# A change to a kernel

A Trainium2 kernel in Tile. Each change is traced through the code before it is run; then its result is given, and at the end why.

## The inputs

From the reference program:

~~~python
D_MODEL = 1024
BATCH = 1
SEQ = 256
DEPTH = 2
N_MIXERS = 2
N_RET = (DEPTH + 1) // 2
N_LRU = DEPTH // 2
RET_HEADS = D_MODEL // 256
RET_DK = 256
RET_DV = 2 * RET_DK
RET_QK_W = RET_HEADS * RET_DK
RET_V_W = RET_HEADS * RET_DV
RET_CHUNK = 128
ROPE_BASE = 10000.0
LRU_WIDTH = 1536
LRU_BLOCK = 256
LRU_BLOCKS = LRU_WIDTH // LRU_BLOCK
LRU_CONV = 4
LRU_C = 8.0
D_FF = ((8 * D_MODEL // 3 + 255) // 256) * 256
NORM_EPS = 1e-6
DEPTH_2 = 1
GRID_W = 64
CTX_LEN = 256
D_SSD = D_MODEL
SSD_HEADDIM = 64
SSD_HEADS = D_SSD // SSD_HEADDIM
SSD_GROUPS = 4
SSD_HEADS_PER_GROUP = SSD_HEADS // SSD_GROUPS
SSD_STATE = 128
CONV_W = 5
CHUNK = 128
CONV_DIM = D_SSD + 2 * SSD_GROUPS * SSD_STATE
D_FOURIER = D_MODEL // 2
FOURIER_GROUPS = 4
FOURIER_CH = D_FOURIER // FOURIER_GROUPS
D_MIX = D_SSD + D_FOURIER
D_PROJ = D_SSD + CONV_DIM + 2 * SSD_HEADS + D_FOURIER
N_EXPERT_GROUPS = 4
EXPERTS_PER_GROUP = 8
N_EXPERTS = N_EXPERT_GROUPS * EXPERTS_PER_GROUP
TOP_K_INNER = 2
def setup_inputs(seed=0):
    out = dict(first_inputs(seed))
    for name, value in second_inputs(seed + 1).items():
        if name != "x":
            out[name + "_2"] = value
    return out
def setup_inputs(seed=0):
    import zlib
    import numpy as np
    out = dict(_drawn_inputs(seed))
    spreads = {}
    factors = {'lru_gate_b': 14.461,
     'ctx_2': 4.232,
     'norm1_2': 2.885,
     'conv_b_2': 8.0,
     'd_skip_2': 200.0,
     'ssd_norm_2': 3.546,
     'b_rg_2': 21.957,
     'b_re_2': 18.345,
     'norm2_2': 3.251}
    for name, (base, spread) in spreads.items():
        noise = np.random.default_rng([zlib.crc32(name.encode()), seed]).standard_normal(out[name].shape)
        drawn = base * np.exp(spread * noise) if base else spread * noise
        out[name] = jnp.asarray(drawn.astype(out[name].dtype))
    for name, factor in factors.items():
        out[name] = (out[name] * factor).astype(out[name].dtype)
    return out
~~~

## The kernel

This version passes the check below. Parts that the changes do not touch are left out, as marked.

~~~python
from contextlib import ExitStack
import numpy as np
import concourse.bass as bass
import concourse.tile as tile
from concourse import mybir
from concourse._compat import with_exitstack
F32 = mybir.dt.float32
F32R = mybir.dt.float32r
I32 = mybir.dt.int32
AF = mybir.ActivationFunctionType
ALU = mybir.AluOpType
AX = mybir.AxisListType
PSUM = bass.MemoryType.PSUM
DRAM = bass.MemoryType.DRAM
D = 1024
# ... lines 16 to 25 left out
        self.at = {}
# ... lines 27 to 30 left out
PP = Cols((
# ... lines 32 to 36 left out
def tok(t):
    return slice(t * 128, t * 128 + 128)
@with_exitstack
def tile_model(ctx: ExitStack, tc: tile.TileContext, A, out, dbg=None):
    nc = tc.nc
    V, S, PE, G, SP = nc.vector, nc.scalar, nc.tensor, nc.gpsimd, nc.sync
    const = ctx.enter_context(tc.tile_pool(name="const", bufs=1))
    chunk = ctx.enter_context(tc.tile_pool(name="chunk", bufs=1))
# ... lines 45 to 47 left out
    psum = ctx.enter_context(tc.tile_pool(name="psum", bufs=4, space=PSUM))
    def show(name, t):
        if dbg is not None and name in dbg:
            SP.dma_start(out=dbg[name], in_=t)
    def wpsum(shape, name="pw"):
        return psum.tile(shape, F32, tag="w", name=name)
    def apsum(name):
        return psum.tile([128, 2, 512], F32, tag="acc", name=name, bufs=2)
    def accs():
        return [apsum(f"acc{t}") for t in range(2)]
    def split(dst, src, low=V):
        S.copy(out=dst[0], in_=src)
# ... lines 60 to 65 left out
        w = [pool.tile(list(src.shape), F32R, tag=n, name=n, bufs=HALVES if pool is chunk else HALVES_MOE) for n in ("hi", "lo")]
# ... lines 67 to 76 left out
                self.raw = pool.tile(list(self.src.shape), F32, tag=tag, name="raw", bufs=bufs)
# ... lines 78 to 85 left out
    def run(steps):
        chunks = [c for c, _ in steps if c is not None]
        at = 0
# ... lines 89 to 98 left out
    def do(f, *a):
        return None, lambda: f(*a)
    def mixed(steps, extras, first=0, every=1):
        out_, extras = [], list(extras)
        for i, s_ in enumerate(steps):
# ... lines 104 to 108 left out
        PE.matmul(o, a[0], b[0], start=first, stop=False)
        PE.matmul(o, a[0], b[1], start=False, stop=False)
        PE.matmul(o, a[1], b[0], start=False, stop=last)
# ... lines 112 to 116 left out
    def by_column(w, c0):
        return Chunk(rows_of(w, 0, D, c0, 256), lambda r: [r[:, :, tok(f)] for f in range(2)])
# ... lines 119 to 123 left out
        ps = wpsum([128, 2, T], "ws")
# ... lines 125 to 128 left out
    def xstat(o, hs, hT, c):
        for i in range(2):
            for j in range(2):
                k = c * 4 + i * 2 + j
                for t in range(2):
                    mm3(o[t], part(hT, ALL, k, tok(t)), part(hs[i], ALL, j), k == 0, k == 7)
    def rows_in(acc, hs, lhs, k0, first, last):
        for t in range(2):
            for i in range(2):
                for n in range(2):
                    mm3(acc[t][:, n], part(lhs, ALL, k0 + i, tok(t)), part(hs[i], ALL, 0, slice(n * 512, n * 512 + 512)),
# ... lines 140 to 154 left out
        V.tensor_scalar(out=i, in0=x.bitcast(I32), scalar1=1, scalar2=None, op0=ALU.arith_shift_right)
        V.tensor_scalar(out=i, in0=i, scalar1=-1.0, scalar2=1597463007.0, op0=ALU.mult, op1=ALU.add)
# ... lines 157 to 162 left out
        S.activation(out=junk, in_=src, func=AF.Square, accum_out=ss)
        ms = small.tile([128, 1], F32, name="ms")
        V.tensor_scalar(out=ms, in0=ss, scalar1=1.0 / D, scalar2=EPS, op0=ALU.mult, op1=ALU.add)
# ... lines 166 to 170 left out
    def flipped(xn, c):
        ps = wpsum([128, 2, T], "pT")
        for j in range(2):
            for t in range(2):
                PE.transpose(ps[:, j, tok(t)], xn[:, t, tok(2 * c + j)], ident)
        return ps
    def normed_flipped():
        xn = bnd.tile([128, 2, D], F32, name="xn", tag="xn")
        o = [apsum("pT").rearrange("p a (b c) -> p (a b) c", b=2) for _ in range(2)]
        for t in range(2):
            r = rstd_of(x[:, t], xn[:, t])
            chain[0] = V.tensor_scalar(out=xn[:, t], in0=x[:, t], scalar1=r, scalar2=RS, op0=ALU.mult, op1=ALU.mult).ins
            for i, ps in enumerate(o):
                for j in range(4):
                    PE.transpose(ps[:, j, tok(t)], xn[:, t, tok(4 * i + j)], ident)
        return o
    def normed_T(gain):
        pT = normed_flipped()
        hT = parts(bnd, [128, 8, T], "hT")
        for d in range(8):
            ps = pT[d // 4][:, d % 4]
            g = col(gain, d)
            S.activation(out=hT[0][:, d], in_=ps, func=AF.Copy, scale=g)
# ... lines 194 to 196 left out
    def modulated(pool, hT, ps, which, d):
# ... lines 198 to 201 left out
        S.copy(out=hT[0][:, d:d + 2], in_=full)
        V.tensor_tensor(out=hT[1][:, d:d + 2], in0=full, in1=hT[0][:, d:d + 2].bitcast(F32), op=ALU.subtract)
# ... lines 204 to 216 left out
    for t in range(2):
        SP.dma_start(out=x[:, t], in_=A["x"][tok(t), :])
    ident = const.tile([128, 128], F32, name="ident")
    SP.dma_start(out=ident, in_=A["ident"])
    pp = const.tile([128, PP.n], F32, name="pp")
    SP.dma_start(out=pp, in_=A["pp"])
    def col(name, i=0, n=1, p=128):
        o, _ = PP.at[name]
        return pp[0:p, o + i:o + i + n]
    ones = const.tile([128, 128], F32, name="ones")
    G.memset(ones, 1.0)
# ... lines 228 to 232 left out
    G.memset(tiny, 1e-34)
    def softplus(pool, v, n, p=128):
        t = [pool.tile([p, n], F32, name=f"sp{i}", bufs=1) for i in range(4)]
        V.scalar_tensor_tensor(out=t[0], in0=v, scalar=-1.0, in1=v, op0=ALU.mult, op1=ALU.max)
        S.activation(out=t[0], in_=t[0], func=AF.Exp, scale=-1.0)
        V.tensor_scalar(out=t[1], in0=t[0], scalar1=1.0, scalar2=None, op0=ALU.add)
        S.activation(out=t[2], in_=t[1], func=AF.Ln)
        V.tensor_scalar(out=t[1], in0=t[1], scalar1=-1.0, scalar2=None, op0=ALU.add)
        V.tensor_scalar(out=t[3], in0=t[1], scalar1=0.0, scalar2=None, op0=ALU.is_equal)
        V.tensor_tensor(out=t[1], in0=t[1], in1=t[3], op=ALU.add)
        V.reciprocal(out=t[1], in_=t[1])
        V.tensor_tensor(out=t[2], in0=t[2], in1=t[3], op=ALU.add)
        V.tensor_tensor(out=t[2], in0=t[2], in1=t[1], op=ALU.mult)
        V.tensor_tensor(out=t[2], in0=t[2], in1=t[0], op=ALU.mult)
        V.scalar_tensor_tensor(out=t[0], in0=v, scalar=0.0, in1=t[2], op0=ALU.max, op1=ALU.add)
        return t[0]
    def parameters():
        with tc.tile_pool(name="par", bufs=1) as p:
# ... lines 251 to 258 left out
            for i, n in enumerate(("c", "cc")):
                th = p.tile([128, 8], F32, name="cth")
                S.activation(out=th, in_=col(n, 0, 8), func=AF.Tanh, scale=0.5)
# ... lines 262 to 270 left out
    def retention(extras):
        P = Phase()
        wi, wo = A["ret_w_in"], A["ret_w_out"]
        st = [{} for _ in range(4)]
        g = {}
        def begin():
# ... lines 277 to 310 left out
        def values(h, c):
            def emit(hs):
                if c == 0:
                    st[h]["o"] = [wpsum([128, 512], "xs") for _ in range(2)]
                xstat(st[h]["o"], hs, g["hT"], c)
                if c:
                    st[h]["v"] = v = g["p"].tile([128, 2, 512], F32, name="v")
                    for t in range(2):
                        S.copy(out=v[:, t], in_=st[h]["o"][t])
                    scores(h)
            return by_row(wi, c * 512, 2 * D + h * 512), emit
        def gate(h, c):
            def emit(hs):
                if c == 0:
                    st[h]["o"] = [wpsum([128, 512], "xs") for _ in range(2)]
                o = st[h]["o"]
                xstat(o, hs, g["hT"], c)
                if c:
                    st[h]["sg"] = sg = g["p"].tile([128, 2, 512], F32, name="sg")
                    for t in range(2):
                        S.activation(out=sg[:, t], in_=o[t], func=AF.Tanh, scale=0.5)
                        V.scalar_tensor_tensor(out=sg[:, t], in0=sg[:, t], scalar=1.0, in1=o[t], op0=ALU.add, op1=ALU.mult)
                    heads_out(h)
            return by_row(wi, c * 512, 4 * D + h * 512), emit
        def heads_out(h):
# ... lines 336 to 340 left out
            for t in range(2):
                o.append(wpsum([128, 512], "o"))
                for i, (a, b) in enumerate(((0, 0),) if t == 0 else ((1, 0), (2, 1))):
# ... lines 344 to 363 left out
        def end():
# ... lines 365 to 367 left out
        for h in range(4):
# ... lines 369 to 371 left out
            steps += [gate(h, 0), gate(h, 1)]
        steps += [wout(2, 0), wout(2, 1), do(turned, 3), wout(3, 0), wout(3, 1)]
        return [do(begin)] + mixed(steps, extras, 4, 2) + [do(end)]
    def ffn(layer, gain, fillers, extras, first, every):
# ... lines 376 to 378 left out
        def begin():
# ... lines 380 to 383 left out
        def gate(j):
            def emit(hs):
                g["g"] = wstat(hs, g["hT"])
            return by_column(wi, j * 256), emit
        def up(j):
            def emit(hs):
# ... lines 390 to 392 left out
                S.activation(out=th, in_=gp, func=AF.Tanh, scale=0.5)
# ... lines 394 to 402 left out
        def end():
            add_normed(g["acc"], g["gain"])
            P.done()
        steps = [gate(0), up(0)]
        for j in range(11):
            if j < 10:
                steps += [gate(j + 1), up(j + 1)]
            steps.append(down(j))
        return [do(begin)] + fillers + mixed(steps, extras, first, every) + [do(end)]
    def lru(fillers, extras):
# ... lines 413 to 415 left out
        def begin():
# ... lines 417 to 420 left out
        def branch(n):
            def emit(hs):
# ... lines 423 to 425 left out
                S.activation(out=sq, in_=yp, func=AF.Square, scale=0.044715 ** 0.5)
                V.scalar_tensor_tensor(out=sq, in0=sq, scalar=1.0, in1=yp, op0=ALU.add, op1=ALU.mult)
                S.activation(out=sq, in_=sq, func=AF.Tanh, scale=0.7978845608028654)
# ... lines 429 to 431 left out
        def conv(n):
            def emit(hs):
# ... lines 434 to 436 left out
                for j in range(2):
                    f = 2 * n + j
                    S.activation(out=uc[:, j], in_=up[:, j], func=AF.Identity, scale=col("lcw", f * 4 + 3), bias=col("lcb", f))
# ... lines 440 to 447 left out
        def gates(n):
            src = rows_of(A["lru_gate_w"][n], 0, 512)
            def emit(hs):
# ... lines 451 to 454 left out
                for q in range(2):
                    ps = wpsum([128, 2, T], "pg")
                    for j in range(2):
                        for k in range(2):
                            mm3(ps[:, j], part(w, ALL, 2 * q + k, tok(j)), part(uT, ALL, k), k == 0, k == 1)
                    t = lp.tile([128, 2, T], F32, name=f"th{q}", bufs=1)
                    for j in range(2):
                        f = q * 12 + 2 * n + j
                        S.activation(out=t[:, j], in_=ps[:, j], func=AF.Tanh, scale=0.5, bias=hgb[:, f:f + 1])
# ... lines 464 to 468 left out
                S.activation(out=a, in_=z, func=AF.Exp, scale=-1.0)
# ... lines 470 to 487 left out
        def end():
# ... lines 489 to 497 left out
        return [do(begin)] + fillers + mixed(steps + [down(5)], extras, 1) + [do(end)]
    mod_d = dram.tile([4, D], F32, name="mod_d")
    smod = const.tile([128, 2, 8], F32, name="smod")
    def mod_columns(c0, n, pool, at):
        g = {}
        def columns(c):
            def emit(hs):
# ... lines 505 to 509 left out
                S.copy(out=g["r"][0:n, c * 256:c * 256 + 256], in_=ps[0:n])
# ... lines 511 to 514 left out
    def mod_sums(c0, n, pool, at):
        g = {}
        def rows(r):
            def emit(hs):
                if r == 0:
                    g["a"] = [pool().tile([128, D], F32, name=f"moda{i}", bufs=1) for i in range(n)]
                for k in range(2):
                    for i, a in enumerate(g["a"]):
# ... lines 523 to 528 left out
        return [rows(r) for r in range(4)] + [do(lambda: at(g["a"]))]
    def shifts1(r):
        ps = wpsum([128, 8, 2], "pm")
        for d in range(8):
            PE.transpose(ps[:, d], r[0:2, tok(d)], ident[0:2, 0:2])
        V.tensor_tensor(out=sb1[:, :, 1], in0=ps.rearrange("p d i -> p i d"), in1=col("bsh", 0, 8).unsqueeze(1).to_broadcast([128, 2, 8]), op=ALU.add)
    def scales1(a):
        ps = wpsum([128, 2, 8, 2], "pm")
        for i in range(2):
            for d in range(8):
                PE.matmul(ps[:, i, d], a[i][:, tok(d)], ones[:, 0:2], start=True, stop=True)
        t = small.tile([128, 2, 8], F32, name="mt", bufs=1)
        V.tensor_tensor(out=t, in0=ps[:, :, :, 0], in1=col("bsc", 0, 8).unsqueeze(1).to_broadcast([128, 2, 8]), op=ALU.add)
        V.scalar_tensor_tensor(out=sb1[:, :, 0], in0=t, scalar=1.0, in1=col("n1", 0, 8).unsqueeze(1).to_broadcast([128, 2, 8]),
                               op0=ALU.add, op1=ALU.mult)
    def router():
        w, b = col("wr", 0, 288).rearrange("p (k e) -> p k e", k=8), col("br", 0, 36)
        ps = wpsum([128, 36], "pm")
        for k in range(8):
            PE.matmul(ps, smod[:, 1, k:k + 1].to_broadcast([128, 128]), w[:, k], start=k == 0, stop=k == 7)
        V.tensor_tensor(out=b, in0=b, in1=ps, op=ALU.add)
        V.scalar_tensor_tensor(out=w, in0=w, scalar=RS, in1=smod[:, 0].unsqueeze(2).to_broadcast([128, 8, 36]), op0=ALU.mult, op1=ALU.mult)
    def kept(v, pool, r):
# ... lines 552 to 560 left out
        if v in (3, 4):
            ps = wpsum([128, 8, 2], "pm")
            for d in range(8):
                PE.matmul(ps[:, d], b[:, tok(d)], ones[0:1, 0:2], start=True, stop=True)
# ... lines 565 to 576 left out
    def conv_silu(pool, ps, f0, dst, **kw):
        v = pool.tile([128, 2, T], F32, name="cv", **kw)
        for j in range(2):
            f = f0 + j
            S.activation(out=v[:, j], in_=ps[:, j], func=AF.Identity, scale=hcw[:, f * 5 + 2:f * 5 + 3], bias=hcb[:, f:f + 1])
# ... lines 582 to 586 left out
        S.activation(out=dst, in_=v, func=AF.Tanh)
        V.scalar_tensor_tensor(out=dst, in0=dst, scalar=1.0, in1=v, op0=ALU.add, op1=ALU.mult)
    def load_wdt(pool):
        raw = pool.tile([128, 8, 32], F32, name="wdtr")
# ... lines 591 to 596 left out
        V.tensor_scalar(out=v, in0=ps[0:32], scalar1=col("dtb", p=32), scalar2=None, op0=ALU.add)
        dt = softplus(pool, v, T, 32)
        V.tensor_scalar(out=v, in0=dt, scalar1=nA, scalar2=None, op0=ALU.mult)
        return dt, v
    def by_token(o, ps, dt, v):
        for t in range(2):
            for i, src in enumerate((dt, v)):
                PE.transpose(ps[:, t, i], src[:, tok(t)], ident[0:32, 0:32])
        S.copy(out=o, in_=ps)
    class Context:
        def begin(self):
# ... lines 608 to 621 left out
            def weights():
                self.w = w = self.cp.tile([128, 2, 2, 16], F32, name="cw")
                ps = wpsum([128, 2, 2, 16], "pc")
                for t in range(2):
                    for d in range(2):
                        for tt in range(2):
                            lhs = self.cum[:, tt, 1, t * 128 + 1:t * 128 + 129] if d == 0 else self.cum[:, tt, 0, tok(t)]
# ... lines 629 to 632 left out
            return [do(load)] + [do(features, c) for c in range(4)] + [do(steps), do(turned), do(weights)]
        def project(self, c):
            def emit(hs):
                self.u[c] = u = self.cp.tile([128, 2, T], F32, name="cu", bufs=2)
                S.copy(out=u, in_=wstat(hs, self.hT))
            return by_column(A["w_in"], D + c * 256), emit
        def after(self, *cs_):
# ... lines 640 to 642 left out
            def turned(c):
                ps = wpsum([128, 2, T], "pT")
                for t in range(2):
                    for j in range(2):
                        PE.transpose(ps[:, t, tok(j)], self.s[c][:, j, tok(t)], ident)
                if c >= 4:
                    S.copy(out=self.btok[:, :, (c - 4) * 256:(c - 3) * 256], in_=ps)
# ... lines 650 to 656 left out
            def states(c):
                ps = wpsum([128, 2, T], "ph")
                for d in range(2):
                    for t in range(2):
                        PE.matmul(ps[:, d], self.btok[:, t, tok(c)], self.xw[c][:, t, d], start=t == 0, stop=t == 1)
                S.copy(out=h0[:, :, c * 256:c * 256 + 256], in_=ps)
# ... lines 663 to 665 left out
            return [do(later, f, c) for c in cs_ for f in (conv, turned, states) if c < 4 or f is not states]
        u, s, xw = {}, {}, {}
    def mixer(then, later):
# ... lines 669 to 671 left out
        def begin():
# ... lines 673 to 675 left out
            pT = normed_flipped()
            g["hT"] = hT = parts(bnd, [128, 8, T], "hT")
            for c in range(4):
                modulated(g["dtp"], hT, pT[c // 2][:, c % 2 * 2:c % 2 * 2 + 2], 0, 2 * c)
# ... lines 680 to 682 left out
            S.copy(out=g["idr"], in_=ident[0:16, 0:16])
# ... lines 684 to 688 left out
            g["dt"] = time_steps(g["dtp"], hT, apsum("dt")[:, 0, 0:T])
        def sums():
            dp, dt = g["dtp"], g["dt"]
            dtda = g["dtda"]
            by_token(dtda, apsum("dtT")[:, 0, 0:128].rearrange("p (t i h) -> p t i h", t=2, i=2), *dt)
            ps = apsum("pa")[:, 0].rearrange("p (d c) -> p d c", d=2)
# ... lines 695 to 699 left out
            S.copy(out=ar, in_=ps[0:16])
            split(g["aT"], ar)
            ps = apsum("pac")[:, 0, 0:64].rearrange("p (t d h) -> p t d h", t=2, d=2)
            for t in range(2):
                for d in range(2):
                    PE.transpose(ps[:, t, d], ar[:, d, tok(t)], ident[0:16, 0:16])
            S.copy(out=g["ac"], in_=ps)
            g["dp"].done()
        def scan_pool():
            m2 = g["m2"] = Q.pool("mix2", 2)
            for i in range(2):
                xs = m2.tile([128, 2, 4, 128], F32, name=f"xs{i}", bufs=1)
                G.memset(xs[:, :, 0:4:2, 64:128], 0.0)
                G.memset(xs[:, :, 1:4:2, 0:64], 0.0)
                g["xs", i] = xs
            g["dftc"] = m2.tile([128, 2, 128], F32, name="dftc", bufs=1)
            SP.dma_start(out=g["dftc"], in_=A["dftc"])
            g["dftl"] = m2.tile([128, 2, 2, T], F32, name="dftl", bufs=1)
            SP.dma_start(out=g["dftl"], in_=A["dftl"])
            g["wf"] = m2.tile([128, 4, 128], F32, name="wf", bufs=1)
            SP.dma_start(out=g["wf"], in_=A["w_four"].rearrange("g c d -> c g d"))
        def states(c):
            def emit(hs):
                g["ps"] = wstat(hs, g["hT"])
                state_conv(c)
            return by_column(w_in, 2 * D + c * 256), emit
        def state_conv(c):
            g["bc", c] = t = g["mp"].tile([128, 2, T], F32, name="bT" if c < 2 else "cT", bufs=1)
            conv_silu(g["mp"], g["ps"], 8 + 2 * c, t, bufs=2)
        def early(c):
            def emit(hs):
                g["ps", c] = wstat(hs, g["hT"])
            return by_column(w_in, 2 * D + c * 256), emit
        def early_conv(c):
            g["ps"] = g["ps", c]
            state_conv(c)
        def channels(c):
            def emit(hs):
                g["xsT", c] = xsT = g["m2"].tile([128, 2, T], F32, name="xsT")
                conv_silu(g["mp"], wstat(hs, g["hT"]), 2 * c, xsT, bufs=2)
            return by_column(w_in, D + c * 256), emit
        def by_tok(c):
            ps = wpsum([128, 2, T], "pT")
            for t in range(2):
                for j in range(2):
                    PE.transpose(ps[:, t, tok(j)], g["xsT", c][:, j, tok(t)], ident)
            pv = ps.rearrange("p t (h q) -> p t h q", q=64)
            xs = g["xs", c % 2]
            S.copy(out=xs[:, :, 0:4:2, 0:64], in_=pv[:, :, 0:4:2])
            S.copy(out=xs[:, :, 1:4:2, 64:128], in_=pv[:, :, 1:4:2])
            bT, cT = g["bc", c // 2][:, c % 2], g["bc", 2 + c // 2][:, c % 2]
            ps = wpsum([128, 2, T], "pcb")
            for t in range(2):
                PE.matmul(ps[:, t], bT[:, tok(t)], cT, start=True, stop=True)
            g["cb"] = g["m2"].tile([128, 2, T], F32, name="cb", bufs=1)
            S.copy(out=g["cb"], in_=ps)
        def gate(c):
            def emit(hs):
                zp = wstat(hs, g["hT"])
                g["sz", c] = s = g["m2"].tile([128, 2, T], F32, name="sz")
                S.activation(out=s, in_=zp, func=AF.Tanh, scale=0.5)
                V.scalar_tensor_tensor(out=s, in0=s, scalar=1.0, in1=zp, op0=ALU.add, op1=ALU.mult)
            return by_column(w_in, c * 256), emit
        def fourier(c):
            def emit(hs):
                g["fT"] = g["m2"].tile([128, 2, T], F32, name="fT", bufs=1)
                S.copy(out=g["fT"], in_=wstat(hs, g["hT"]))
            return by_column(w_in, 3104 + c * 256), emit
        def four_1():
            g["fcs"] = g["m2"].tile([128, 2, 2, 2, 128], F32, name="fcs", bufs=1)
            for j in range(2):
                ps = wpsum([128, 2, T], "pf")
                for t in range(2):
                    PE.matmul(ps[:, t], g["fT"][:, j, tok(t)], g["dftc"], start=True, stop=True)
                S.copy(out=g["fcs"][:, j].rearrange("p t s m -> p t (s m)"), in_=ps)
        def four_2():
            ps = wpsum([128, 2, T], "pf2")
            for j in range(2):
                for n in range(4):
                    PE.matmul(ps[:, j], g["fcs"][:, j, n // 2, n % 2], g["dftl"][:, n // 2, n % 2], start=n == 0, stop=n == 3)
            g["fsp"] = g["m2"].tile([128, 2, T], F32, name="fsp", tag="fT", bufs=1)
            S.copy(out=g["fsp"], in_=ps)
        def four_3(c):
            ps = wpsum([128, 2, T], "pf3")
            for j in range(2):
                PE.matmul(ps[:, j], g["wf"][:, 2 * c + j], g["fsp"][:, j], start=True, stop=True)
            split(part(g["fo"], ALL, slice(2 * c, 2 * c + 2)), ps)
        def scan_in(p):
            m2, mask, ac, dt, cb, c = g["m2"], g["mask"], g["ac"], g["dtda"][:, :, 0], g["cb"], p // 2
            cT = g["bc", 2 + c // 2][:, c % 2]
            par = apsum("par")
            ex = m2.tile([128, 2, T], F32, name="ex")
            g["m", p] = []
            for e in range(2):
# ... lines 794 to 799 stand in the diff
                sg = m2.tile([128, 6, 128], F32, name="sg")
                for o, n, i0, d, t in ((0, 2, 0, 0, 0), (2, 1, 0, 1, 0), (3, 2, 0, 1, 1), (5, 1, 1, 0, 1)):
                    q = slice(i0 * 128, (i0 + n) * 128)
                    mk = mask[:, d, q] if t == d else mask[:, 0, 0:128] if d == 0 else mask[:, 1, 128:256]
                    V.scalar_tensor_tensor(out=sg[:, o:o + n].rearrange("p b c -> p (b c)"), in0=ph[:, d, q],
                                           scalar=ac[:, t, d, h:h + 1], in1=mk, op0=ALU.subtract, op1=ALU.min)
                S.activation(out=sg, in_=sg, func=AF.Exp)
                m = m2.tile([128, 2, T], F32, name="m", bufs=2)
                for t in range(2):
                    o = t * 16 + h
                    V.tensor_scalar(out=m[:, t], in0=sg[:, 3 * t:3 * t + 2].rearrange("p b c -> p (b c)"), scalar1=dt[:, t, o:o + 1],
                                    scalar2=None, op0=ALU.mult)
                    o = (1 - t) * 16 + h
                    V.scalar_tensor_tensor(out=m[:, t, tok(t)], in0=sg[:, 3 * t + 2], scalar=dt[:, t, o:o + 1],
                                           in1=m[:, t, tok(t)], op0=ALU.mult, op1=ALU.add)
                G.tensor_tensor(out=m, in0=m, in1=cb, op=ALU.mult)
                g["m", p].append(m)
            po = wpsum([128, 2, T], "po")
            for d in range(2):
                PE.matmul(po[:, d], h0[:, d, tok(p)], cT, start=True, stop=True)
            V.tensor_tensor(out=ex, in0=ex, in1=po, op=ALU.mult)
            g["exs", p] = exs = m2.tile([128, T], F32, name="exs", bufs=1)
            G.tensor_tensor(out=exs, in0=ex[:, 0], in1=ex[:, 1], op=ALU.add)
        def scan_out(p):
            m2, c, j, yT = g["m2"], p // 2, p % 2, g["yT"]
            py = wpsum([128, T], "py")
            for e in range(2):
                for t in range(2):
                    PE.matmul(py, g["xs", c % 2][:, t, 2 * j + e], g["m", p][e][:, t], start=e == 0 and t == 0, stop=e == 1 and t == 1)
            y = m2.tile([128, T], F32, name="y", bufs=1)
            V.scalar_tensor_tensor(out=y, in0=g["xsT", c][:, j], scalar=col("dsk", p), in1=py, op0=ALU.mult, op1=ALU.add)
            V.tensor_tensor(out=y, in0=y, in1=g["exs", p], op=ALU.add)
            V.scalar_tensor_tensor(out=y, in0=g["sz", c][:, j], scalar=0.5, in1=y, op0=ALU.mult, op1=ALU.mult)
            sq = m2.tile([128, T], F32, name="sq" if p else "sqs", bufs=1)
            S.activation(out=sq, in_=y, func=AF.Square)
            if p == 0:
                g["sqs"] = sq
            else:
                G.tensor_tensor(out=g["sqs"], in0=g["sqs"], in1=sq, op=ALU.add)
            S.activation(out=yT[0][:, p], in_=y, func=AF.Copy, scale=col("sn", p))
            V.scalar_tensor_tensor(out=yT[1][:, p], in0=y, scalar=col("sn", p), in1=yT[0][:, p].bitcast(F32),
                                   op0=ALU.mult, op1=ALU.subtract)
        def scale():
            m2 = g["m2"]
            ps = wpsum([128, 2, 2], "psr")
            for t in range(2):
                PE.matmul(ps[:, t], g["sqs"][:, tok(t)], ones[:, 0:2], start=True, stop=True)
            ms_ = small.tile([128, 2], F32, name="ms2")
            V.tensor_scalar(out=ms_, in0=ps[:, :, 0], scalar1=1.0 / D, scalar2=EPS, op0=ALU.mult, op1=ALU.add)
            g["r"] = r = small.tile([128, 2], F32, name="ry", bufs=1)
            V.tensor_scalar(out=r, in0=rsqrt(ms_, 2), scalar1=RS, scalar2=None, op0=ALU.mult)
            g["g1"] = g1 = m2.tile([128, D], F32, name="g1", tag="dftl", bufs=1)
            SP.dma_start(out=g1, in_=mod_d[0].partition_broadcast(128))
        def rows2():
            later["mod2"] = t = bnd.tile([128, 2, D], F32, name="mod2", tag="hT1")
            for i in range(2):
                SP.dma_start(out=t[:, i], in_=mod_d[2 - i].partition_broadcast(128))
            V.tensor_scalar(out=t[:, 0], in0=t[:, 0], scalar1=RS, scalar2=None, op0=ALU.mult)
        def out_y(c):
            def emit(hs):
                if c == 0:
                    g["accy"] = accs()
                rows_in(g["accy"], hs, g["yT"], 2 * c, c == 0, c == 3)
                if c == 3:
                    mo = bnd.tile([128, 2, D], F32, name="mo", tag="hT0")
                    for t in range(2):
                        V.scalar_tensor_tensor(out=mo[:, t], in0=g["accy"][t].rearrange("p a b -> p (a b)"),
                                               scalar=g["r"][:, t:t + 1], in1=g["g1"], op0=ALU.mult, op1=ALU.mult)
                        V.tensor_tensor(out=x[:, t], in0=x[:, t], in1=mo[:, t], op=ALU.add)
            return wide(w_out, c * 256), emit
        def out_four(c):
            def emit(hs):
                if c == 0:
                    g["accf"] = [[wpsum([128, 512], "accf") for _ in range(2)] for _ in range(2)]
                for t in range(2):
                    for i in range(2):
                        for n in range(2):
                            mm3(g["accf"][t][n], part(g["fo"], ALL, 2 * c + i, tok(t)), part(hs[i], ALL, 0, slice(n * 512, n * 512 + 512)),
                                c == 0 and i == 0, c == 1 and i == 1)
            return wide(w_out, D + c * 256), emit
        def end():
            mo = bnd.tile([128, 2, D], F32, name="mf", tag="hT0")
            for t in range(2):
                for n in range(2):
                    c = slice(n * 512, n * 512 + 512)
                    V.tensor_tensor(out=mo[:, t, c], in0=g["accf"][t][n], in1=g["g1"][:, c], op=ALU.mult)
                    V.tensor_tensor(out=x[:, t, c], in0=x[:, t, c], in1=mo[:, t, c], op=ALU.add)
            Q.done()
            P.done()
        def low(step):
            for i in LOWS:
# ... lines 891 to 903 stand in the diff
            low(cc[i])
        return st_
    def first_max(pool, v, shape, name):
        n = shape[-1]
        m = pool.tile(shape[:-1] + [1], F32, name=f"m_{name}")
        V.tensor_reduce(out=m, in_=v, axis=AX.X, op=ALU.max)
        eq = pool.tile(shape, F32, name=f"eq_{name}")
        desc = col("desc", 8 - n, n).unsqueeze(1)
        V.tensor_tensor(out=eq, in0=v, in1=m.to_broadcast(shape), op=ALU.is_equal)
        V.tensor_tensor(out=eq, in0=eq, in1=desc.to_broadcast(shape), op=ALU.mult)
        f = pool.tile(shape[:-1] + [1], F32, name=f"f_{name}")
        V.tensor_reduce(out=f, in_=eq, axis=AX.X, op=ALU.max)
        V.tensor_tensor(out=eq, in0=eq, in1=f.to_broadcast(shape), op=ALU.is_equal)
        return eq, m
    def route(pool, xT, r, before, rank, gates, M):
        def tl(shape, name):
            return pool.tile(shape, F32, name=name)
        wr = col("wr", 0, 288).rearrange("p (k e) -> p k e", k=8)
        br = col("br", 0, 36)
        ps = apsum("lg")
        E, L = tl([128, 2, 32], "E"), tl([128, 2, 4], "L")
        for t in range(2):
            for k in range(8):
                PE.matmul(ps[:, t, 0:36], xT[:, k, tok(t)], wr[:, k], start=k == 0, stop=k == 7)
            V.scalar_tensor_tensor(out=E[:, t], in0=ps[:, t, 4:36], scalar=r[t], in1=br[:, 4:36], op0=ALU.mult, op1=ALU.add)
            V.scalar_tensor_tensor(out=L[:, t], in0=ps[:, t, 0:4], scalar=r[t], in1=br[:, 0:4], op0=ALU.mult, op1=ALU.add)
        E = E.rearrange("p t (g e) -> p (t g) e", g=4)
        o1, m1 = first_max(pool, E, [128, 8, 8], "1")
        og, mg = first_max(pool, L, [128, 2, 4], "g")
        V.scalar_tensor_tensor(out=E, in0=o1, scalar=-3e38, in1=E, op0=ALU.mult, op1=ALU.add)
        V.tensor_tensor(out=L, in0=L, in1=mg.to_broadcast([128, 2, 4]), op=ALU.subtract)
        S.activation(out=L, in_=L, func=AF.Exp)
        o2, m2 = first_max(pool, E, [128, 8, 8], "2")
        hot = [o.rearrange("p (t g) e -> p t (g e)", t=2) for o in (o1, o2)]
        both = og.rearrange("p t g -> p (t g)").unsqueeze(2).to_broadcast([128, 8, 8])
        for o in (o1, o2):
            V.tensor_tensor(out=o, in0=o, in1=both, op=ALU.mult)
        V.tensor_tensor(out=M, in0=hot[0], in1=hot[1], op=ALU.add)
        ps = apsum("rk")[:, 0, 0:64].rearrange("p (t e) -> p t e", t=2)
        for t in range(2):
            for s in range(t + 1):
                PE.matmul(ps[:, t], before[:, s, tok(t)], M[:, s], start=s == 0, stop=s == t)
        V.scalar_tensor_tensor(out=rank, in0=M, scalar=-1000.0, in1=ps, op0=ALU.mult, op1=ALU.add)
        def weigh():
            pg = tl([128, 2, 1], "pg")
            V.tensor_reduce(out=pg, in_=L, axis=AX.X, op=ALU.add)
            e2 = tl([128, 8, 1], "e2")
            V.tensor_tensor(out=e2, in0=m2, in1=m1, op=ALU.subtract)
            S.activation(out=e2, in_=e2, func=AF.Exp)
            g1 = tl([128, 2, 4], "g1")
            V.scalar_tensor_tensor(out=g1, in0=e2.rearrange("p (t g) o -> p t (g o)", t=2), scalar=1.0,
                                   in1=pg.to_broadcast([128, 2, 4]), op0=ALU.add, op1=ALU.mult)
            V.reciprocal(out=g1, in_=g1)
            f1 = g1.rearrange("p t g -> p (t g)").unsqueeze(2)
            V.tensor_tensor(out=e2, in0=e2, in1=f1, op=ALU.mult)
            V.tensor_tensor(out=o1, in0=o1, in1=f1.to_broadcast([128, 8, 8]), op=ALU.mult)
            V.tensor_tensor(out=o2, in0=o2, in1=e2.to_broadcast([128, 8, 8]), op=ALU.mult)
            V.tensor_tensor(out=gates, in0=hot[0], in1=hot[1], op=ALU.add)
        return weigh
    def experts(g, fillers):
        P = Phase()
        st = {}
        def begin():
            mp = g["p"] = P.pool("moe", 2)
            before = mp.tile([128, 2, T], F32, name="before", tag="gu0")
            SP.dma_start(out=before, in_=A["cum"][:, :, 0, 0:T])
            for n in ("rank", "gates", "M"):
                g[n] = mp.tile([128, 2, N_E], F32, name=n, bufs=1)
# ... lines 972 to 988 stand in the diff
            with tc.tile_pool(name="route", bufs=1) as p:
                weigh = route(p, xT, r, before, g["rank"], g["gates"], g["M"])
                gather(0)
                weigh()
            g["tp"] = tp = [bnd.tile([128, 2, D], F32R, name=f"tp{i}", tag=f"hT{i}") for i in range(2)]
            for t in range(2):
                split(part(tp, ALL, t), xm[:, t])
            V.tensor_tensor(out=g["i2"], in0=ident[:, 0:64], in1=ident[:, 64:128], op=ALU.add)
            for d in range(2):
                gathered(0, d)
            g["acc"] = accs()
            raws.extend([mp] * RAWS_MOE + [bnd])
            halfs.extend([mp] * HALVES_MOE)
        def gather(b):
            mp, rank = g["p"], g["rank"]
            slot = col("slot", 0, 64).unsqueeze(1).unsqueeze(1).to_broadcast([128, 2, 2, 64])
            s4 = mp.tile([128, 2, 2, 2, 64], F32R, name="s4")
            for t in range(2):
                V.tensor_tensor(out=s4[:, t], in0=slot,
                                in1=rank[:, t, 2 * b:2 * b + 2].unsqueeze(2).unsqueeze(3).to_broadcast([128, 2, 2, 64]),
                                op=ALU.is_equal)
            st["b", b] = s4, mp.tile([128, 8, 2, 2, 64], F32R, name="xg")
        def gathered(b, c):
            tp, (s4, xg) = g["tp"], st["b", b]
            ps = wpsum([128, 512], "ga").rearrange("p (d e i s) -> p d e i s", d=2, e=2, i=2)
            for j in range(2):
                for i in range(2):
                    for t in range(2):
                        PE.matmul(ps[:, j, :, i], tp[i][:, t, tok(2 * c + j)], s4[:, t, :, 0], start=t == 0, stop=t == 1)
            if b or c % 2 == 0:
                S.copy(out=xg[:, 2 * c:2 * c + 2], in_=ps)
            else:
                V.tensor_copy(out=xg[:, 2 * c:2 * c + 2], in_=ps)
        def into(e, i, c):
            def emit(hs):
                if c == 0:
                    st["ps"] = wpsum([128, 512], "gu")
                ps, xg = st["ps"], st["b", e // 2][1]
                for n in range(2):
                    for j in range(2):
                        k = 4 * c + 2 * n + j
                        for q in range(2):
                            PE.matmul(ps, xg[:, k, e % 2].rearrange("p i s -> p (i s)"), hs[n][q][:, j],
                                      start=k == 0 and q == 0, stop=k == 7 and q == 1)
                if c:
                    st["gu", e, i] = o = g["p"].tile([128, 512], F32, name=f"gu{i}")
                    S.copy(out=o, in_=ps)
            return by_row(A["w_eg" if i == 0 else "w_eu"][e], c * 512, 0), emit
        def hidden(e):
            mp = g["p"]
            ps = wpsum([128, 2, 4, 64], "tr")
            for i in range(2):
                for f in range(4):
                    PE.matmul(ps[:, i, f], st["gu", e, i][:, tok(f)], g["i2"], start=True, stop=True)
            th = mp.tile([128, 4, 64], F32, name="th")
            S.activation(out=th, in_=ps[:, 0], func=AF.Tanh, scale=0.5)
            V.scalar_tensor_tensor(out=th, in0=th, scalar=1.0, in1=ps[:, 0], op0=ALU.add, op1=ALU.mult)
            V.scalar_tensor_tensor(out=th, in0=th, scalar=0.5, in1=ps[:, 1], op0=ALU.mult, op1=ALU.mult)
            hh = mp.tile([128, 4, 2, 64], F32R, name="hh")
            S.copy(out=hh[:, :, 0], in_=th)
            (G if e < N_E - 1 else V).tensor_tensor(out=hh[:, :, 1], in0=th, in1=hh[:, :, 0].bitcast(F32), op=ALU.subtract)
            st["h", e] = hh
        def slots(e):
            mp = g["p"]
            s2 = st["b", e // 2][0][:, :, e % 2].bitcast(F32).rearrange("p t a s -> p t (a s)")
            ps = wpsum([128, 2 * T], "st")
            for t in range(2):
                PE.transpose(ps[:, tok(t)], s2[:, t], ident)
            for t in range(2):
                PE.matmul(ps[:, T:T + 1], s2[:, t], g["gates"][:, t, e:e + 1], start=t == 0, stop=t == 1)
            sT = mp.tile([128, T], F32R, name="sT", bufs=3)
            S.copy(out=sT, in_=ps[:, 0:T])
            gs = mp.tile([128, 1], F32, name="gs")
            V.tensor_copy(out=gs, in_=ps[:, T:T + 1])
            st["t", e] = sT, gs
        def down(e, n):
            def emit(hs):
                (_, gs), hh = st["t", e], st["h", e]
                ps = wpsum([128, 512], "y")
                for i in range(2):
# ... lines 1069 to 1074 left out
                S.activation(out=y[0], in_=ps, func=AF.Copy, scale=gs)
                V.scalar_tensor_tensor(out=y[1], in0=ps, scalar=gs, in1=y[0].bitcast(F32), op0=ALU.mult, op1=ALU.subtract)
            return by_row(A["w_ed"][e], 0, n * 512), emit
        def scatter(e, n):
            for t in range(2):
                for q in range(2):
                    PE.matmul(g["acc"][t][:, n], st["t", e][0][:, tok(t)], st["y", e, n][q], start=e == 0 and q == 0,
                              stop=e == N_E - 1 and q == 1)
        def rows_of_end():
            mp = g["p"]
            g["g2"] = g2 = mp.tile([128, 2, D], F32, name="g2", tag="xg")
            SP.dma_start(out=g2[:, 0], in_=mod_d[3].partition_broadcast(128))
            SP.dma_start(out=g2[:, 1], in_=A["final_norm"].partition_broadcast(128))
            g["y"] = mp.tile([128, 2, D], F32, name="fin", tag="raw", bufs=RAWS_MOE)
            g["ss"] = [small.tile([128, 2], F32, name="ssf", bufs=2) for _ in range(2)]
        def finish(n):
            y, c, g2 = g["y"], slice(n * 512, n * 512 + 512), g["g2"]
            for t in range(2):
                V.tensor_tensor(out=y[:, t, c], in0=g["acc"][t][:, n], in1=g2[:, 0, c], op=ALU.mult)
# ... lines 1094 to 1096 left out
                (V if n and t else G).tensor_tensor(out=y[:, t, c], in0=x[:, t, c], in1=g2[:, 1, c], op=ALU.mult)
            if n == 0:
                V.tensor_scalar(out=g["ss"][0], in0=g["ss"][0], scalar1=1.0 / D, scalar2=EPS, op0=ALU.mult, op1=ALU.add)
        def end():
# ... lines 1101 to 1104 left out
            for t in range(2):
                V.tensor_scalar(out=y[:, t], in0=y[:, t], scalar1=r[:, t:t + 1], scalar2=RS, op0=ALU.mult, op1=ALU.mult)
                SP.dma_start(out=out[tok(t), :], in_=y[:, t])
# ... lines 1108 to 1122 left out
        steps = [do(begin)] + fillers
        for e in range(N_E - 1):
# ... lines 1125 to 1128 left out
            if b < N_E // 2:
                own = mixed(own, [do(gathered, b, d) for d in (2, 3)] if e % 2 else [do(gather, b), do(gathered, b, 0), do(gathered, b, 1)], 2)
            late = []
            for n, f in enumerate((hidden, slots)):
                late.append(([do(scatter, e - 2, n)] if e > 1 else []) + ([do(f, e - 1)] if e else []))
            if e == 0:
                late[0] = [do(gathered, 0, d) for d in (2, 3)]
            steps += own[:1] + late[0] + own[1:2] + late[1] + own[2:]
        e = N_E - 1
        return steps + [
            into(e, 0, 0), do(scatter, e - 2, 0), do(hidden, e - 1), into(e, 0, 1), do(scatter, e - 2, 1), do(slots, e - 1),
            into(e, 1, 0), do(slots, e), into(e, 1, 1), do(rows_of_end), down(e - 1, 0), do(hidden, e), do(scatter, e - 1, 0), down(e - 1, 1),
            down(e, 0), do(scatter, e - 1, 1), down(e, 1), do(scatter, e, 0), do(finish, 0), do(scatter, e, 1), do(finish, 1), do(end)]
    def rest(tp, go):
        with tc.tile_pool(name="rest", bufs=2) as rp:
            tT = parts(rp, [128, 8, T], "rT", bufs=1)
            for q in range(2):
                for c in range(4):
                    S.copy(out=tT[q][:, 2 * c:2 * c + 2], in_=flipped(tp[q].bitcast(F32), c))
            y = rp.tile([128, 2, D], F32, name="ry", bufs=1)
            V.memset(y, 0.0)
            with tc.For_i(0, N_E, 1) as e:
                aT = parts(rp, [128, 4, T], "ra")
                for c in range(2):
# ... lines 1153 to 1156 left out
                    S.activation(out=th, in_=pair[0], func=AF.Tanh, scale=0.5)
# ... lines 1158 to 1162 left out
                for n in range(2):
                    hs = by_row(A["w_ed"][bass.ds(e, 1)].rearrange("o k c -> (o k) c"), 0, n * 512).halves()
                    o = [wpsum([128, 512], "ro") for _ in range(2)]
                    for i in range(2):
                        for j in range(2):
                            k = 2 * i + j
                            for t in range(2):
                                mm3(o[t], part(aT, ALL, k, tok(t)), part(hs[i], ALL, j), k == 0, k == 3)
# ... lines 1171 to 1173 left out
            g2 = rp.tile([128, 2, D], F32, name="rg2", bufs=1)
            SP.dma_start(out=g2[:, 0], in_=mod_d[3].partition_broadcast(128))
            SP.dma_start(out=g2[:, 1], in_=A["final_norm"].partition_broadcast(128))
            V.tensor_scalar(out=g2[:, 1], in0=g2[:, 1], scalar1=RS, scalar2=None, op0=ALU.mult)
            for t in range(2):
                V.tensor_tensor(out=y[:, t], in0=y[:, t], in1=g2[:, 0], op=ALU.mult)
                V.tensor_tensor(out=x[:, t], in0=x[:, t], in1=y[:, t], op=ALU.add)
                r = rstd_of(x[:, t], y[:, t])
                V.scalar_tensor_tensor(out=y[:, t], in0=x[:, t], scalar=r, in1=g2[:, 1], op0=ALU.mult, op1=ALU.mult)
                SP.dma_start(out=out[tok(t), :], in_=y[:, t])
# ... lines 1184 to 1200 left out
    steps = [do(open_sums)]
    steps += retention(mod_sums(D, 2, lambda: mods["p"], scales1))
    steps += [do(me.close), do(show, "x1", x), do(open_context)]
    steps += ffn(0, "ng02", mod_columns(0, 2, lambda: cx.c0, shifts1), cx.begin(), 0, 2)
    steps += [do(c0.close), do(show, "x2", x)]
    steps += lru([cx.project(c) for c in (4, 5, 0)], cx.after(4, 5, 0))
    steps += [do(show, "x3", x), do(open_sums)]
# ... lines 1208 to 1211 left out
    steps += [do(me.close), do(ce.close), do(show, "x4", x)]
    steps += mixer(ke.close, moe)
    steps += [do(show, "x5", x)]
    steps.append(do(fill_es.close))
    steps += experts(moe, [])
    run(steps)
def host_arrays(inp):
# ... lines 1219 to 1236 left out
    g2 = lambda n: np.asarray(inp[n + "_2"])[0]
    put("cw", g2("conv_w").reshape(5, 16, 128).transpose(2, 1, 0).reshape(128, 80))
    put("cb", cols(g2("conv_b")))
    pp[0:32, PP.at["dtb"][0]] = g2("dt_bias").reshape(-1)
    pp[0:32, PP.at["alog"][0]] = g2("a_log").reshape(-1)
    put("dsk", cols(np.repeat(g2("d_skip"), 64)))
    put("sn", cols(g2("ssd_norm")))
    put("n1", cols(g2("norm1")))
    put("bsh", cols(g2("b_mod")[0:1024]))
    put("bsc", cols(g2("b_mod")[1024:2048]))
    put("c", cols(inp["c_2"]))
    put("cc", cols(inp["c_ctx_2"]))
    wr = np.concatenate([g2("w_rg"), g2("w_re").transpose(1, 0, 2).reshape(1024, 32)], 1)
# ... lines 1250 to 1252 left out
    put("br", np.concatenate([g2("b_rg"), g2("b_re").reshape(32)])[None])
    a["pp"] = pp
    for n in ("w_mod", "b_mod", "w_in", "w_out", "norm2", "w_eg", "w_eu", "w_ed", "w_four"):
        a[n] = g2(n)
# ... lines 1257 to 1268 left out
    a["ident"] = np.eye(128, dtype=f)
# ... lines 1270 to 1290 left out
~~~

## The check

Each version is built for the chip and then run in the instruction-level simulator with its race detector on. The run must end, and the outputs must be finite and agree with the reference within bounds. A version can fail by a data race, a semaphore race, a deadlock, NaN or inf, wrong values, a read of memory that it has not written, or a refusal by the build. The simulator fills memory that was never written with NaN and refuses most reads of bytes that still belong to an earlier tile. Tile gives a tile its slot at its first write; tiles of one tag take their slots in the order in which the code first writes them, while other ready work may be reordered; a deadlock over slots is found when the kernel is built.

## Change 1, to the kernel above

~~~diff
--- before.py
+++ after.py
@@ -794,6 +794,8 @@
                 h = 2 * p + e
                 for i, a in enumerate(g["aT"]):
                     PE.matmul(par[:, e], g["idr"][:, h:h + 1].to_broadcast([16, 128]), a, start=i == 0, stop=i == 1)
+            for e in range(2):
+                h = 2 * p + e
                 pe = slice(e * 64, e * 64 + 64)
                 ph = par[:, e].rearrange("p (d c) -> p d c", d=2)
                 S.activation(out=ex[pe], in_=ph[pe], func=AF.Exp)
@@ -891,13 +893,13 @@
                 step[0].low[i] = G
             return step
         g2 = mod_columns(5 * D, 1, lambda: g["dtp"], lambda r: kept(5, lambda: g["dtp"], lambda c: r[0:1, c]))
-        st_ = [do(begin)] + g2 + [early(2), early(0), do(early_conv, 2), do(early_conv, 0), do(sums), do(then), do(scan_pool), channels(0), gate(0),
-            do(by_tok, 0), do(scan_in, 0), channels(1), do(scan_out, 0), do(scan_in, 1), gate(1), do(scan_out, 1),
-            do(by_tok, 1), do(scan_in, 2), fourier(0), do(scan_out, 2), do(scan_in, 3), do(four_1), states(3), do(scan_out, 3), do(four_2),
-            states(1), do(four_3, 0), channels(2), gate(2),
-            do(by_tok, 2), do(scan_in, 4), channels(3), do(scan_out, 4), do(scan_in, 5), gate(3), do(scan_out, 5),
-            do(by_tok, 3), do(scan_in, 6), fourier(1), do(rows2), do(scan_out, 6), do(scan_in, 7), do(four_1), out_y(0), do(scan_out, 7), do(four_2),
-            out_y(1), do(scale), do(four_3, 1), out_y(2), out_y(3), out_four(0), out_four(1), do(end),
+        st_ = [do(begin)] + g2 + [early(2), early(0), do(early_conv, 2), do(early_conv, 0), do(sums), do(then), do(scan_pool), channels(0), gate(0), fourier(0),
+            do(by_tok, 0), do(scan_in, 0), channels(1), do(scan_out, 0), do(scan_in, 1), gate(1), do(scan_out, 1), do(four_1),
+            do(by_tok, 1), do(scan_in, 2), states(3), do(scan_out, 2), do(four_2), do(scan_in, 3), states(1), do(scan_out, 3),
+            do(four_3, 0), channels(2), gate(2), fourier(1),
+            do(by_tok, 2), do(scan_in, 4), channels(3), do(scan_out, 4), do(scan_in, 5), gate(3), do(scan_out, 5), do(four_1),
+            do(by_tok, 3), do(scan_in, 6), out_y(0), do(rows2), do(scan_out, 6), do(four_2), do(scan_in, 7), out_y(1), do(scan_out, 7),
+            do(four_3, 1), do(scale), out_y(2), out_y(3), out_four(0), out_four(1), do(end),
         ]
         cc = [s_ for s_ in st_ if s_[0] is not None and s_ not in g2]
         for i in LOWC:
@@ -972,17 +974,13 @@
             g["i2"] = mp.tile([128, 64], F32, name="i2", bufs=1)
             xm = bnd.tile([128, 2, D], F32, name="xm", tag="xn")
             xT = mp.tile([128, 8, T], F32, name="xT", tag="xg")
-            pT = [apsum("pT").rearrange("p a (b c) -> p (a b) c", b=2) for _ in range(2)]
+            pT = [apsum("pT").rearrange("p a (b c) -> p (a b) c", b=4) for _ in range(2)]
             r = []
             for t in range(2):
-                for i, ps in enumerate(pT):
-                    for j in range(4):
-                        PE.transpose(ps[:, j, tok(t)], x[:, t, tok(4 * i + j)], ident)
-                    o = xT[:, 4 * i:4 * i + 4, tok(t)]
-                    if i:
-                        V.tensor_copy(out=o, in_=ps[:, :, tok(t)])
-                    else:
-                        S.copy(out=o, in_=ps[:, :, tok(t)])
+                for j in range(8):
+                    PE.transpose(pT[t][:, j], x[:, t, tok(j)], ident)
+                for i, copy in enumerate((S.copy, V.tensor_copy)):
+                    copy(out=xT[:, 4 * i:4 * i + 4, tok(t)], in_=pT[t][:, 4 * i:4 * i + 4])
                 r.append(rstd_of(x[:, t], xm[:, t]))
                 V.scalar_tensor_tensor(out=xm[:, t], in0=x[:, t], scalar=r[t], in1=g["mod2"][:, 0], op0=ALU.mult, op1=ALU.mult)
                 G.tensor_tensor(out=xm[:, t], in0=xm[:, t], in1=g["mod2"][:, 1], op=ALU.add)
~~~

### Trace

1. The diff, hunk by hunk.
- Hunk 1, `scan_in`: the loop over `e` is cut in two. The matmuls into `par[:, e]` for both heads come first, then the `ex`, `sg` and `m` work. It touches `par` (pool tag `acc`, two PSUM banks) and the variable `h`.
- Hunk 2, the list `st_`: `fourier`, `four_1`, `four_2`, `states(3)`, `states(1)`, `out_y(0)`, `out_y(1)`, `rows2` and `scale` move. It touches tags `fT`, `fcs`, `bT`, `cT`, `cv`, `w`, `acc`, `dftl`, `hT1`, and the index list `LOWC`.
- Hunk 3, `experts.begin`: `pT` becomes one tile per token half, with eight transposes per tile. It touches tag `acc`, `xT`, and the two evacuating copies.

2. Hunk 1: does the second loop use a stale `h`, or do the two heads meet in a bank? The added line `h = 2 * p + e` recomputes it. For p=0, h is 0 then 1; for p=3, 6 then 7; for p=7, 14 then 15. `par` is `[128, 2, 512]` F32, 4096 bytes per partition, so `par[:, 0]` is one 2 KiB bank and `par[:, 1]` the next. Each group opens with `start=i == 0` and closes with `stop=i == 1` in its own bank. The Trainium skill's PSUM page has the opening matmul clear bits only in the bank that holds its output, so head 1 leaves head 0's sum alone. The read `ph = par[:, e]...` follows the writes of that bank and is tracked. Closed.

3. Hunk 3: shape. `apsum` gives `[128, 2, 512]`; with `b=4`, c is 128 and `(a b)` is 8, so `pT[t]` is `[128, 8, 128]`. Transposes j=0..3 fall in bank 0 and j=4..7 in bank 1. The copies read `pT[t][:, 0:4]` and `pT[t][:, 4:8]`, each `[128, 4, 128]`, into `xT[:, 4 * i:4 * i + 4, tok(t)]`, also `[128, 4, 128]`. For t=0 and t=1, i=0 and 1, all eight d and both token halves of `xT` are filled. ScalarE reads bank 0 and VectorE bank 1, so they do not collide; both engines may read PSUM. Two `acc` tiles are taken as before. Closed.

4. Hunk 2, tag `fT` (one slot, shared by `fT` and `fsp`). First trip: `fourier(0)` writes `fT`, `four_1` reads it, `four_2` writes `fsp`, `four_3(0)` reads it, and only then comes `fourier(1)`. Second trip: `fourier(1)`, `four_1`, `four_2`, `four_3(1)`. `fcs` is written by the second `four_1` after the first `four_2` has read it. Each reader has the bytes written under its own name; `dftc`, `dftl` and `wf` come from `scan_pool`, which still precedes `fourier(0)`. Closed.

5. Tags `bT` and `cT`, one slot each. `states(3)` now stands between `scan_in(2)` and `scan_in(3)`. `scan_in(3)` has c=1 and reads `g["bc", 2][:, 1]`, the tile whose slot `g["bc", 3]` wants. Is that a cycle? The first write of the new tile is the `S.activation(out=dst, in_=v, func=AF.Tanh)` of `conv_silu`; it waits until the `po` matmul of `scan_in(3)` has read the old tile. That matmul needs `h0`, the old `cT` and a `w` slot. The `w` tiles ahead of it are `ws` of `states(3)`, `py` of `scan_out(2)` and `pf2`; `ws` feeds `v` before that Tanh, and none of these needs the new `cT`. `cv` has two slots, so `v` of `states(3)` has one, and the next use after `states(1)` is `channels(2)`, behind `scan_in(3)`. The blocked Tanh can therefore be overtaken by other ready work, and the printed lines show no cycle. The five lines inside `conv_silu` are left out, so this stays as an order that looks workable. `states(1)` follows `by_tok(1)`, the last reader of `g["bc", 0]`.

6. Tags `exs`, `cb`, `m`: each `scan_out(p)` still stands before `scan_in(p+1)`; `by_tok(1)` comes after `scan_in(1)`. `LOWC` picks among the chunk steps: 2 early, 4 channels, 4 gate, 2 fourier, 2 states, 4 out_y and 2 out_four are 20 before and after. A different step may have a piece split on GpSimd, but the count of indices is unchanged. `LOWC` itself is left out. Nothing comes of this place on what is printed.

7. `rows2` and `scale`. `rows2` takes tag `hT1` in `bnd` after `gate(3)`, the last reader of `g["hT"]`. `scale` writes `g1` under tag `dftl` after the second `four_2`, and it needs `g["sqs"]`, complete after `scan_out(7)`. Both orders hold.

8. Tag `acc`: `return psum.tile([128, 2, 512], F32, tag="acc", name=name, bufs=2)`, so two slots. Who takes them at the tail of the list? `scan_in(p)` takes one by `par = apsum("par")`, released once both heads' `ex` and `sg` have read it. `out_y(0)` runs `g["accy"] = accs()`, two more tiles of the tag. The new order is
`do(scan_in, 6), out_y(0), do(rows2), do(scan_out, 6), do(four_2), do(scan_in, 7), out_y(1), do(scan_out, 7)`.
The first writes in the tag thus run: par(6), acc0, acc1, par(7). In the old list `out_y(0)` stood after `scan_in(7)`, giving par(6), par(7), acc0, acc1.

9. Could acc0 and acc1 be given back before par(7) needs a slot? They accumulate over `rows_in(g["accy"], hs, g["yT"], 2 * c, c == 0, c == 3)` with c=0..3 and are read only under `if c == 3`, by the `V.scalar_tensor_tensor` that writes `mo`. Their last accessor is therefore in `out_y(3)`. Its `rows_in` has k0=6 and reads `yT` columns 6 and 7. Column 7 is written by `scan_out(7)` in `S.activation(out=yT[0][:, p], ...)` from `y`, which needs `py`, a sum over `g["m", 7]`. Those `m` tiles come from `sg`, read from `ph`, which is par(7).

10. The chain closes: par(7) waits for acc0 or acc1 to be released; they wait for `out_y(3)`; that waits for `scan_out(7)`, which waits for par(7). Could reordering put par(7) ahead? Tiles of one tag are first written in code order, and acc0 and acc1 are written by `out_y(0)` before `scan_in(7)`. Their operands are available: `out_y(0)` uses `yT` columns 0 and 1 from `scan_out(0)` and `scan_out(1)`. So both slots go to the accumulators and par(7) gets none. A third slot does not exist: `bufs=2` is fixed in `apsum`.

11. Weighing. Hunks 1 and 3 hold, and the `fT`, `exs` and `cb` orders hold. The `cT` overlap of step 5 looks workable. The `acc` cycle of steps 8 to 10 is independent of the schedule, and a deadlock over slots is met when the kernel is built, before any value is computed. The forecast is a deadlock at `scan_in(7)`.

Verdict before the run: it deadlocks (chance of passing: 3 in 100).

### Result

The version deadlocked.

~~~text
DeadlockException: Deadlock detected!
Tile par_9740 (needed by I-9742, InstMatmult from kernel.py::796) is waiting for a slot of tag 'acc' of pool 'psum' (bufs=2); all of that tag's slots are held by acc0_9685, acc1_9686.
Tile hi_9968 (needed by I-9970, InstTensorCopy from kernel.py::59) is waiting for a slot of tag 'hi' (without tag= or offset=, a tile's tag is its name) of pool 'chunk' (bufs=5); all of that tag's slots are held by hi_9861, hi_9891, hi_9895, hi_9930, hi_9934.
Tile raw_10192 (needed by I-10193, InstDMACopy from kernel.py::78) is waiting for a slot of tag 'raw' (without tag= or offset=, a tile's tag is its name) of pool 'chunk' (bufs=5); all of that tag's slots are held by raw_10190, raw_9855, raw_9889, raw_9928, raw_9966.
If the tiles on a line above must be live at the same time, raise bufs= for their tag or give some of them another tag.
  line 1285, in kernel: with tile.TileContext(nc) as tc:
~~~

## Trying a fix

Steps 8 to 10 found it: `par_9740`, wanted by the matmul at line 796, is par(7), and `acc0_9685` and `acc1_9686` are `out_y(0)`'s accumulators in both `acc` slots. Only `out_y(0)` has to move, behind `scan_in(7)`; the stalled `hi` and `raw` tiles are likely its consequence.

~~~diff
--- before.py
+++ after.py
@@ -899,5 +899,5 @@
             do(four_3, 0), channels(2), gate(2), fourier(1),
             do(by_tok, 2), do(scan_in, 4), channels(3), do(scan_out, 4), do(scan_in, 5), gate(3), do(scan_out, 5), do(four_1),
-            do(by_tok, 3), do(scan_in, 6), out_y(0), do(rows2), do(scan_out, 6), do(four_2), do(scan_in, 7), out_y(1), do(scan_out, 7),
+            do(by_tok, 3), do(scan_in, 6), do(rows2), do(scan_out, 6), do(four_2), do(scan_in, 7), out_y(0), out_y(1), do(scan_out, 7),
             do(four_3, 1), do(scale), out_y(2), out_y(3), out_four(0), out_four(1), do(end),
         ]
~~~

First writes in `acc` become par(6), par(7), acc0, acc1. Each par is released by its own Exp and mask reads, with no need of `out_y`. The 20 chunk steps keep their order, so `LOWC` picks the same ones. Two `out_y` steps now stand together, but `yT` columns 0 to 3 are written by then. The message names no `cT` tile, which favours the overlap of step 5; the left-out lines remain the main risk. Chance of passing: 92 in 100.

The patched version passed the check.

The run confirms the forecast for the check; the patched version was not run on a chip. The patch cures the fault by reordering alone, with no slot added. It gives up one placement of change 1: `out_y(0)` no longer fills the place between `scan_in(6)` and `rows2`, and now stands directly before `out_y(1)`. Hunks 1 and 3 were not tested alone.

## Why change 1 failed

The deciding rule is that tiles of one tag are first written in code order and hold their slots until their last accessor; the order of first writes comes from the statement of the check, and the message shows both slots held by the accumulators, whose last accessor is in `out_y(3)`. Before change 1, `out_y(0)` stood after `scan_in(7)`, so both last `par` tiles had their slots before the accumulators took theirs for the whole of `out_y(0)` to `out_y(3)`.

On a chip. The build stops while the instructions are being ordered, so no program exists and nothing reaches a chip.

The trace in hindsight. The forecast of a deadlock was right, and steps 8 to 10 decided it and hold. Step 6 holds in its count of 20 chunk steps, and its order, each `scan_out(p)` before `scan_in(p+1)`, holds for all p from 0 to 6.

Step 5 rested on left-out lines of `conv_silu`, and step 6 on the unprinted `LOWC`. The message lists no wait on `cT`, and the patched version keeps `states(3)` between `scan_in(2)` and `scan_in(3)`, so its pass bears out that the `cT` overlap is workable.

To carry over. When steps are reordered in a Tile kernel, list the first writes of each tag in the new order, and check that the tiles that hold all of a tag's slots, such as long-lived accumulators, do not need a later tile of that tag before one of them can be released.
